# A change to a kernel

A Trainium2 kernel in raw Bass. Each change is traced through the code before it is run; then its result is given, and at the end why.

## The inputs

From the reference program:

~~~python
D_MODEL = 1024
BATCH = 1
SEQ = 512
DEPTH = 2
DEC_BATCH = 1
DEC_SEQ = 32
PAST_LEN = 256
CHUNK = 64
Q_BLOCK = 128
EPS = 1e-6
ROPE_BASE = 10000.0
F32 = jnp.float32
N_AB = DEPTH // 2
N_CD = DEPTH // 2
RET_HEADS = 4
RET_DK = 64
RET_DV = 128
SB_HEADS = 8
SB_DH = 64
BAND_HEADS = 8
BAND_DH = 64
BAND_CHUNKS = 8
BAND_WINDOW = BAND_CHUNKS * CHUNK
REL_CLIP = 128
SSD_HEADS = 8
SSD_P = 64
SSD_GROUPS = 2
SSD_N = 128
SSD_CONV = 4
SSD_INNER = SSD_HEADS * SSD_P
SSD_CONV_DIM = SSD_INNER + 2 * SSD_GROUPS * SSD_N
D_FF = 2816
RET_QK_W = RET_HEADS * RET_DK
RET_V_W = RET_HEADS * RET_DV
SB_W = SB_HEADS * SB_DH
BAND_W = BAND_HEADS * BAND_DH
AB_IN = 2 * RET_QK_W + 2 * RET_V_W + 3 * SB_W
AB_OUT = RET_V_W + SB_W
CD_IN = 3 * BAND_W + SSD_INNER + SSD_CONV_DIM + SSD_HEADS
CD_OUT = BAND_W + SSD_INNER
kernel_name = 'hybrid_streaming_encoder_step'
~~~

The reference program's inputs, by name, type and shape:

~~~text
x_prompt: float32 [1, 512, 1024]
x_sample: float32 [1, 32, 1024]
state_ret: float32 [1, 1, 4, 64, 128]
cache_sb_k: float32 [1, 1, 256, 8, 64]
cache_sb_v: float32 [1, 1, 256, 8, 64]
cache_band_k: float32 [1, 1, 256, 8, 64]
cache_band_v: float32 [1, 1, 256, 8, 64]
state_ssm: float32 [1, 1, 8, 64, 128]
state_conv: float32 [1, 1, 3, 1024]
norm_g: float32 [2, 3, 1024]
ffn_w_in: float32 [2, 2, 1024, 5632]
ffn_w_out: float32 [2, 2, 2816, 1024]
final_g: float32 [1024]
w_in_ab: float32 [1, 1024, 3072]
ret_gain: float32 [1, 512]
w_out_ab: float32 [1, 1024, 1024]
w_in_cd: float32 [1, 1024, 3080]
rel_bias: float32 [1, 8, 257]
conv_w: float32 [1, 4, 1024]
conv_b: float32 [1, 1024]
dt_bias: float32 [1, 8]
a_log: float32 [1, 8]
d_skip: float32 [1, 8]
ssd_gain: float32 [1, 512]
w_out_cd: float32 [1, 1024, 1024]
~~~

## The kernel

This version passes the check below. Parts that the changes do not touch are left out, as marked.

~~~python
from contextlib import ExitStack
import numpy as np
import concourse.bass as bass
from concourse import mybir
ALU = mybir.AluOpType
ACT = mybir.ActivationFunctionType
AXX = mybir.AxisListType.X
F32 = mybir.dt.float32
F32R = mybir.dt.float32r
P = 128
LP, LS = 512, 32
T = LP + LS
# ... lines 13 to 73 left out
def trunk(nc, ins, outs, ret_cdec):
    with ExitStack() as ctx:
# ... lines 76 to 162 left out
        pt = place("pt", [2, 512], F32, tg_at)
        bsm = place("bsm", [2, PAST + LS], F32, u_at)
        kb_t = place("kb_t", [4, PAST], F32, u_at + 10240)
        vb_n = place("vb_n", [2, 512], F32, u_at + 14336)
        assert max(ab_end, cd_end) <= nc.sbuf_usable_end, (ab_end, cd_end, nc.sbuf_usable_end)
        ps = ctx.enter_context(nc.psum_tensor("ps", [P, 8, 512], F32))
        psf = ps[:].rearrange("p b n -> p (b n)")
        def bank(b, lo=0, hi=512, r0=0, r1=P):
            return ps[r0:r1, b, lo:hi]
        def pair(b):
            return ps[:, b:b + 2, 0:HT]
        def halves(ap):
            return ap.rearrange("p (a b) -> p a b", a=2)
        def sem(name):
            return ctx.enter_context(nc.semaphore(name))
        def C(at_, n=P, r0=0, r1=P):
            return const[r0:r1, at_:at_ + n]
        x_loaded = [sem(f"x_loaded{m}") for m in range(DC)]
        par_loaded, const_loaded, tab_loaded = sem("par_loaded"), sem("const_loaded"), sem("tab_loaded")
        cache_loaded, bt_loaded, cdc_loaded = sem("cache_loaded"), sem("bt_loaded"), sem("cdc_loaded")
        raw_loaded = [sem("raw_loaded0"), sem("raw_loaded1")]
        w_high = sem("w_high")
        w_split = [sem("w_split0"), sem("w_split1")]
        prod_done = [sem("prod_done0"), sem("prod_done1")]
        evac = [sem("evac0"), sem("evac1")]
        u_high, u_ready = sem("u_high"), sem("u_ready")
        first_loaded, ones_ready, ss_part = sem("first_loaded"), sem("ones_ready"), sem("ss_part")
        sq_done, ss_added, ss_total, rms_root, rstd_ready = (
            sem("sq_done"), sem("ss_added"), sem("ss_total"), sem("rms_root"), sem("rstd_ready"))
        sil_done, glu_done, act_high, act_ready = (
            sem("sil_done"), sem("glu_done"), sem("act_high"), sem("act_ready"))
        out_done = sem("out_done")
        y_ready = sem("y_ready")
        dve_step, act_step, pool_step = sem("dve_step"), sem("act_step"), sem("pool_step")
        conv_src, tp_done, tp_free = sem("conv_src"), sem("tp_done"), sem("tp_free")
        rot_src, rot_done, rot_free, rg_ready = sem("rot_src"), sem("rot_done"), sem("rot_free"), sem("rg_ready")
        rs_done, rs_att, ro_done, ro_evac, ro_sq, ro_ss, ro_root, ret_mix, cr_ready = (
            sem("rs_done"), sem("rs_att"), sem("ro_done"), sem("ro_evac"), sem("ro_sq"), sem("ro_ss"),
            sem("ro_root"), sem("ret_mix"), sem("cr_ready"))
        kt_done, kd_ready, st_done, st_ready = sem("kt_done"), sem("kd_ready"), sem("st_done"), sem("st_ready")
        qs_ready, skv_out = sem("qs_ready"), [sem("skv_out0"), sem("skv_out1")]
        rqk_ready, half_done, half_free = sem("rqk_ready"), sem("half_done"), sem("half_free")
        z_done, sb_ln, sb_sp, sb_high, cum_done, sb_w, so_done, so_mix = (
            sem("z_done"), sem("sb_ln"), sem("sb_sp"), sem("sb_high"), sem("cum_done"), sem("sb_w"),
            sem("so_done"), sem("so_mix"))
        conv_acc, conv_out, dt_evac, dt_ln, dt_ready, dtn_done, dtn_ready, a_neg = (
            sem("conv_acc"), sem("conv_out"), sem("dt_evac"), sem("dt_ln"), sem("dt_ready"), sem("dtn_done"),
            sem("dtn_ready"), sem("a_neg"))
        z_silu = sem("z_silu")
        g_done, g_exp, cb_done, hl_ready, seg_done, seg_exp, m_ready, xw_ready, y_done, y_sum, yt_done, yz_done = (
            sem("g_done"), sem("g_exp"), sem("cb_done"), sem("hl_ready"), sem("seg_done"), sem("seg_exp"),
            sem("m_ready"), sem("xw_ready"), sem("y_done"), sem("y_sum"), sem("yt_done"), sem("yz_done"))
        s_scaled, sst_ready, sst_loaded, yss_done, y_root, ssd_mix = (
            sem("s_scaled"), sem("sst_ready"), sem("sst_loaded"), sem("yss_done"), sem("y_root"), sem("ssd_mix"))
        bq_ready = sem("bq_ready")
        bs_done, b_max, b_exp, b_norm, bp_done, bp_copied, bo_done, band_mix, bt_masked = (
            sem("bs_done"), sem("b_max"), sem("b_exp"), sem("b_norm"), sem("bp_done"), sem("bp_copied"),
            sem("bo_done"), sem("band_mix"), sem("bt_masked"))
        y_sq, conv_left = sem("y_sq"), sem("conv_left")
        stages = []
        for f in range(2):
            stages += [(ins["wf_in"][f, 0], GC, DC), (ins["wf_out"][f, 0], DC // 2, GC),
                       (ins["wf_in"][f, 1], GC, DC), (ins["wf_out"][f, 1], DC // 2, GC)]
            if f == 0:
                stages += [(ins["w_ab"], 12, DC), (ins["w_abo"][0], DC // 2, DC // 2),
                           (ins["w_abo"][1], DC // 2, DC // 2)]
        for f in range(2, 4):
            stages += [(ins["wf_in"][f, 0], GC, DC), (ins["wf_out"][f, 0], DC // 2, GC),
                       (ins["wf_in"][f, 1], GC, DC), (ins["wf_out"][f, 1], DC // 2, GC)]
            if f == 2:
                stages += [(ins["w_bv"], 2, DC), (ins["w_dt"], 1, DC), (ins["w_cd"], 10, DC),
                           (ins["w_cdo"][0], DC // 2, DC // 2), (ins["w_cdo"][1], DC // 2, DC // 2)]
        STAGE = {}
        pairs, slot = 0, [0, 0]
        for n, (arr, count, K) in enumerate(stages):
            lone = arr is ins["w_dt"]
            STAGE[n] = (pairs, slot[0], slot[1], count, K, lone)
            pairs += count
            slot = [slot[0] + count, slot[1] + (0 if lone else count)]
        FFN_STAGE = [0, 7, 11, 20]
# ... lines 243 to 251 stand in the diff
        LAST = SB_H
        def pairs_loop(eng, n, body):
            first, _, _, count, _, _ = STAGE[n]
            if count >= 2:
                with eng.Fori(0, count // 2) as i:
                    for j in range(2):
                        body(2 * i + j, (first + j) % 2, i, j)
            if count % 2:
                body(count - 1, (first + count - 1) % 2, count // 2, 0)
        ctx.enter_context(nc.allow_non_contiguous_dma(reason="small tables"))
        block = ctx.enter_context(nc.Block())
        @block.sync
        def _(sp):
            for n, (arr, count, K) in enumerate(stages):
                first, c0, c1, _, _, lone = STAGE[n]
                width = (1 if lone else 2) * K * P
                def load(i, par_, *_):
                    sp.dma_start(wraw[:, par_, 0:width], arr[i]).then_inc(raw_loaded[par_], 16)
                def load_after(i, par_, *_):
                    sp.wait_ge(w_split[1], c1 + i - 1)
                    load(i, par_)
                if n == 0:
                    sp.dma_start(wraw[:, 0, 0:K * P], arr[0][:, 0:K * P]).then_inc(first_loaded, 16)
                    for m in range(1, DC, 2):
                        sp.dma_start(x[:, m, :], ins["x"][m]).then_inc(x_loaded[m], 16)
                    sp.dma_start(wraw[:, 0, K * P:2 * K * P], arr[0][:, K * P:2 * K * P]).then_inc(raw_loaded[0], 16)
                    sp.wait_ge(x_loaded[DC - 1], 16)
                    load(1, 1)
                    with sp.Fori(1, count // 2) as it:
                        for j in range(2):
                            load_after(2 * it + j, j)
                    load_after(count - 1, (count - 1) % 2)
                elif n == CD_IN:
                    for i in range(count):
                        if i == 1:
                            sp.wait_ge(w_split[0], c0)
                        sp.wait_ge(w_split[1], c1 + max(i - 1, 0))
                        load(i, (first + i) % 2)
                else:
                    pairs_loop(sp, n, load_after)
        @block.gpsimd
        def _(pool):
            high = ctx.enter_context(pool.register("highs"))
            pool.reg_mov(high, 0)
            for n, (arr, count, K) in enumerate(stages):
                first, c0, c1, _, _, lone = STAGE[n]
                per = 1 if lone else 2
                def split(i, par_, it, j):
                    start = n == 0 and isinstance(i, int) and i == 0
                    if not start:
                        pool.wait_ge(raw_loaded[par_], 16 * ((first + j) // 2 + 1 + it))
                    for s in range(per):
                        if start:
                            pool.wait_ge((first_loaded, raw_loaded[0])[s], 16)
                        if not isinstance(i, int) or (c0, c1)[s] + i:
                            pool.wait_ge(prod_done[s], (c0, c1)[s] + i)
                        pool.reg_add(high, high, 1)
                        raw = wraw[:, par_, s * K * P:(s + 1) * K * P]
                        nc.gpsimd.tensor_scalar(wh[:, s, 0:K * P], raw, 1.0, 1.0, ALU.mult,
                                                ALU.mult).then_inc(w_high, 1)
                        pool.wait_ge(w_high, pool.snap(high))
                        nc.gpsimd.tensor_tensor(wl[:, s, 0:K * P], raw, wh[:, s, 0:K * P].bitcast(F32),
                                                ALU.subtract).then_inc(w_split[s], 1)
                if n == 0:
                    split(0, 0, 0, 0)
                    split(1, 1, 0, 1)
                    with pool.Fori(1, count // 2) as it:
                        for j in range(2):
                            split(2 * it + j, j, it, j)
                    split(count - 1, (count - 1) % 2, count // 2, 0)
                else:
                    pairs_loop(pool, n, split)
        @block.tensor
        def _(pe):
            def product(s, c, K, act_t, ready, base, k0=0, mixes=None, b0=0):
                pe.wait_ge(w_split[s], c + 1)
                if not isinstance(c, int) or c:
                    pe.wait_ge(evac[s], c)
                for k in range(K):
                    if ready is not None:
# ... lines 332 to 747 left out
            def part(n):
                m, half = n // 2, n % 2
                s, p_ = chunks[m]
                if n == 0:
                    pe.wait_ge(evac[0], c0 + 4)
                elif n == 2:
                    pe.wait_ge(half_free, HALVES_AB + 1)
                elif half and m:
                    pe.wait_ge(half_free, HALVES_AB + m + 1)
                elif m:
                    s_, q_ = chunks[m - 1]
                    pe.wait_ge(evac[s_], (c0, c1)[s_] + q_ + 1)
                half_product(s, (c0, c1)[s] + p_, DC, u, half, 4 if n == 1 else 0)
# ... lines 761 to 826 left out
            def band_s(n):
                c, t = BAND[n]
                B = 2 + 2 * (n % 2)
                if n >= 2:
                    pe.wait_ge(b_max, 2 * (n - 1))
                elif n == 0:
                    pe.wait_ge(seg_exp, 5)
                else:
                    pe.wait_ge(sst_ready, 10)
                if t < TILES:
                    w = (t + 1) * P
                    for e in range(2):
                        r = slice(64 * e, 64 * e + 64)
                        last = nc.tensor.matmul(bank(B + e, 0, w), bq_t[r, c, t * P:(t + 1) * P], bk_t[r, c, 0:w],
                                                start=True, stop=True)
                else:
                    pe.wait_ge(cdc_loaded, 64)
                    pe.wait_ge(bq_ready, 1)
                    for g in range(2):
                        for i in range(2):
                            nc.tensor.matmul(bank(B + g, 0, PAST, 64 * i, 64 * i + 64), bqz[:, 2 * g + i, :, :],
                                             kb_t[:, 2 * g + i, :], start=True, stop=True, skip_group_check=True)
                        for i in range(2):
                            last = nc.tensor.matmul(bank(B + g, PAST, PAST + LS, 64 * i, 64 * i + 64),
                                                    bqz[:, 2 * g + i, :, :], bk_t[:, 2 * g + i, LP:T],
                                                    start=True, stop=True, skip_group_check=True)
                last.then_inc(bs_done, 1)
            def band_turn(n):
                c, t = BAND[n]
                pe.wait_ge(b_norm, n + 1)
                if n:
                    pe.wait_ge(bp_copied, n)
                else:
                    pe.wait_ge(y_root, 1)
                p_ = pr[n % 2]
                for e in range(2):
                    if t < TILES:
                        for j in range(t + 1):
                            last = nc.tensor.transpose(bank(6 + e, j * P, (j + 1) * P), p_[:, e, j * P:(j + 1) * P],
                                                       C(C_ID))
                    else:
                        for j in range(3):
                            m = P if j < 2 else LS
                            last = nc.tensor.transpose(bank(6 + e, j * P, (j + 1) * P, 0, m),
                                                       p_[:, e, j * P:j * P + m], C(C_ID))
                last.then_inc(bp_done, 1)
            def band_out(n):
                c, t = BAND[n]
                pe.wait_ge(bp_copied, n + 1)
                mixed = sum(t_ >= TILES - 1 for _, t_ in BAND[:n])
                if mixed and BAND[n - 1][1] >= TILES - 1:
                    pe.wait_ge(band_mix, mixed)
                if t < TILES:
                    for j in range(t + 1):
                        for e in range(2):
                            h, b = 2 * c + e, 64 * e
                            last = nc.tensor.matmul(bank(1, t * P, (t + 1) * P, b, b + 64),
                                                    bv_n[:, j, h * 64:(h + 1) * 64], pt[:, e, j * P:(j + 1) * P],
                                                    start=(j == 0), stop=(j == t), skip_group_check=True)
                else:
                    for cc in range(4):
                        for j in range(3):
                            m = P if j < 2 else LS
                            for e in range(2):
                                h, b = 2 * cc + e, 64 * e
                                v = vb_n[:, j, h * 64:(h + 1) * 64] if j < 2 else bv_n[0:LS, 4, h * 64:(h + 1) * 64]
                                at_ = j * P + LS * (h % 4)
                                last = nc.tensor.matmul(bank(1, cc * LS, (cc + 1) * LS, b, b + 64), v,
                                                        pt[0:m, h // 4, at_:at_ + LS], start=(j == 0), stop=(j == 2),
                                                        skip_group_check=True)
                last.then_inc(bo_done, 1)
            _, o0, o1, _, KO, _ = STAGE[CD_SSD]
            def ssd_product(j):
                m, half = j // 2, j % 2
                s, c = m % 2, (o0, o1)[m % 2] + m // 2
                if half:
                    pe.wait_ge(half_free, HALVES_CD + m + 1)
                elif m == 0:
                    pe.wait_ge(evac[1], c1 + 10)
                    pe.wait_ge(ssd_mix, 4)
                else:
                    pe.wait_ge(evac[(m - 1) % 2], (o0, o1)[(m - 1) % 2] + (m - 1) // 2 + 1)
                half_product(s, c, KO, a, half, 0)
            part(0)
            part(1)
            part(2)
            pe.wait_ge(conv_out, 4)
            pe.wait_ge(evac[1], c1 + 4)
            pe.wait_ge(dtn_ready, 1)
            ssd_sums(0)
# ... lines 917 to 949 stand in the diff
                    product(s, (c0, c1)[s] + i, K, a, band_mix, 0, 4, [4, 4, 4, 5], 2)
            ffn(3, 5)
            sum_squares(6)
        @block.scalar
        def _(act):
            steps = [0]
            def link(ins_):
                steps[0] += 1
                ins_.then_inc(act_step, 1)
                act.wait_ge(act_step, steps[0])
            act.dma_start(par[:], ins["par"]).then_inc(par_loaded, 16)
            for m in range(0, DC, 2):
                act.dma_start(x[:, m, :], ins["x"][m]).then_inc(x_loaded[m], 16)
            def square(n, m, wait_x):
                wait_x()
                if n == 0:
                    if m >= 2:
                        act.wait_ge(ss_part, m - 1)
                else:
                    act.wait_ge(ss_added, (DC - 1) * (n - 1) + (max(m - 2, 1) if m >= 2 else 0))
                nc.scalar.activation(sq[:, m % 2, :], x[:, m, :], ACT.Square).then_inc(sq_done, 1)
            def root(n):
                act.wait_ge(ss_total, n + 1)
                if n:
                    act.wait_ge(rstd_ready, n)
                nc.scalar.activation(halves(rms[:]), pair(4), ACT.Sqrt, bias=par[:, P_EPS:P_EPS + 1],
                                     scale=1.0 / D).then_inc(rms_root, 1)
            def squares_after(stage, n):
                _, c0, c1, _, _, _ = STAGE[stage]
                for m in range(DC):
                    square(n, m, lambda: act.wait_ge(evac[m % 2], (c0, c1)[m % 2] + m // 2 + 1))
            def ffn(f, n):
                root(n)
                for g in range(G):
                    _, c0, _, _, _, _ = STAGE[FFN_STAGE[f] + 2 * g]
                    with act.Fori(0, GC) as i:
                        act.wait_ge(evac[0], c0 + i + 1)
                        nc.scalar.activation(sil[:], tg[:, 0, :], ACT.Silu).then_inc(sil_done, 1)
                squares_after(FFN_STAGE[f] + 3, n + 1)
            turned = [0]
            def take_turned(dst, lo):
                act.wait_ge(tp_done, turned[0] + 1)
                nc.scalar.copy(dst[:, 0:TILES, lo:lo + P], bank(6).rearrange("p (t c) -> p t c", t=TILES))
                nc.scalar.copy(dst[0:LS, 4, lo:lo + P], bank(7, 0, P, 0, LS)).then_inc(tp_free, 1)
                turned[0] += 1
            for m in range(DC):
                square(0, m, lambda: act.wait_ge(x_loaded[m], 16))
            act.dma_start(const[:], ins["const"]).then_inc(const_loaded, 16)
            act.dma_start(tab[:], ins["tab"]).then_inc(tab_loaded, 16)
            act.wait_ge(par_loaded, 16)
            ffn(0, 0)
            root(1)
            act.dma_start(s0[:], ins["s_ret"]).then_inc(cache_loaded, 16)
            for c in range(4):
                take_turned(rv_n, c * P)
            for c in range(4):
                act.wait_ge(evac[c % 2], STAGE[AB_IN][1 + c % 2] + 2 + c // 2 + 1)
                act.dma_start(outs["sv"][c], tg[:, c % 2, :]).then_inc(skv_out[c % 2], 16)
                take_turned(sv_n, c * P)
            _, c0, c1, _, _, _ = STAGE[AB_IN]
            for c in range(4):
                p_, s = 6 + c // 2, c % 2
                act.wait_ge(evac[s], (c0, c1)[s] + p_ + 1)
                nc.scalar.activation(rg[:, c, :], tg[:, s, :], ACT.Silu).then_inc(rg_ready, 1)
            RET_SEQ = [1, 3, 4, 5]
            def ret_square(h):
                act.wait_ge(ro_evac, RET_SEQ[h])
                nc.scalar.activation(rsq[:, h, 0:LP], ro[:, h, 0:LP], ACT.Square).then_inc(ro_sq, 1)
            def ret_root(h):
                act.wait_ge(ro_ss, h + 2)
                nc.scalar.activation(rsq[:, h, 0:LP], bank(4), ACT.Sqrt,
                                     bias=par[:, P_EPS:P_EPS + 1], scale=1.0 / RET_DV).then_inc(ro_root, 1)
            ret_square(0)
            act.wait_ge(ro_evac, 2)
            nc.scalar.activation(rsq[:, :, LP:T], ro[:, :, LP:T], ACT.Square).then_inc(ro_sq, 1)
            ret_square(1)
            act.wait_ge(ro_ss, 1)
            nc.scalar.activation(rsq[:, :, LP:T], bank(5, 0, P).rearrange("p (h q) -> p h q", h=RET_H), ACT.Sqrt,
                                 bias=par[:, P_EPS:P_EPS + 1], scale=1.0 / RET_DV).then_inc(ro_root, 1)
            ret_root(0)
# ... lines 1030 to 1172 left out
            for n in range(BAND_N):
                band_copy(n)
                if n + 2 < BAND_N:
# ... lines 1176 to 1196 left out
        def _(dve):
# ... lines 1198 to 1305 left out
            def part(n, half):
                s, p_ = chunks[n]
                cols_ = slice(half * HT, (half + 1) * HT)
                if p_ == 7:
                    dst, factor = tg[:, s, cols_], 1.0
                    dve.wait_ge(rg_ready, 1 + s)
                elif p_ < 10:
                    dst, factor = sq_t[:, 2 * (p_ - 8) + s, cols_], DH ** -0.5
                else:
                    dst, factor = sk_t[:, 2 * (p_ - 10) + s, cols_], 1.0
                if half:
                    dve.wait_ge(prod_done[s], count(p_, s))
                else:
                    dve.wait_ge(half_done, n + 1)
                V.scalar_tensor_tensor(dst, bank(7 - half, 0, HT), factor, rstd[:, cols_], ALU.mult,
                                       ALU.mult).then_inc(evac[s] if half else half_free, 1)
# ... lines 1322 to 1551 left out
                    dve.wait_ge(a_neg, 1)
                    V.tensor_scalar(dtda[32:40, :], dtda[0:8, :], ea[0:8, :], -1.0, ALU.mult,
                                    ALU.mult).then_inc(dt_ready, 1)
            chunks = [(s, p_) for p_ in range(4, 10) for s in range(2)]
            def part_evac(n):
                m, half = n // 2, n % 2
                s, p_ = chunks[m]
                cols_ = slice(half * HT, (half + 1) * HT)
                dst = zs[:, m, cols_] if m < 4 else (bq_t, bk_t)[m % 2][:, (m - 4) // 2, cols_]
                if half:
                    dve.wait_ge(prod_done[s], count(p_, s))
                else:
                    dve.wait_ge(half_done, HALVES_AB + m + 1)
                V.scalar_tensor_tensor(dst, bank(4 if n == 1 else 0, 0, HT),
                                       DH ** -0.5 if m >= 4 and m % 2 == 0 else 1.0, rstd[:, cols_],
                                       ALU.mult, ALU.mult).then_inc(evac[s] if half else half_free, 1)
            def heads(ap, n, width=64):
                return ap.unsqueeze(2).broadcast_to([n, SSD_H, width])
            def head_rows(ap, n=P):
                return ap[0:n, :].rearrange("p (h d) -> p h d", h=SSD_H)
            def ssd_gates(t):
                n = P if t < TILES else LS
                if t:
                    dve.wait_ge(seg_done, t)
                V.tensor_tensor(hl[0:n, :, 0:n], C(C_GT, n, 0, n).unsqueeze(1).broadcast_to([n, SSD_H, n]),
                                heads(dtn[0:n, t, 32:40], n, n), ALU.mult).then_inc(hl_ready, 1)
            def ssd_inputs(t):
                n = P if t < TILES else LS
                X3 = head_rows(xs_n[:, t, :], n)
                if t:
                    dve.wait_ge(s_scaled, t)
                    dve.wait_ge(y_done, t)
                link(V.tensor_tensor(head_rows(xd, n), X3, heads(dtn[0:n, t, 0:8], n), ALU.mult))
                dve.wait_ge(g_exp, t + 1)
                V.tensor_tensor(head_rows(xw, n), head_rows(xd, n), heads(eg[0:n, t % 2, 8:16], n),
                                ALU.mult).then_inc(xw_ready, 1)
                link(V.tensor_tensor(cbm[0:n, :, 0:n], bank(1, 256, 512, 0, n).rearrange(
                    "p (g c) -> p g c", g=2)[:, :, 0:n], C(C_LE, n, 0, n).unsqueeze(1).broadcast_to(
                    [n, SSD_G, n]), ALU.mult))
                V.tensor_tensor(head_rows(yt, n), X3, heads(par[0:n, P_DSKIP:P_DSKIP + 8], n), ALU.mult)
            def ssd_matrix(t):
                n = P if t < TILES else LS
                dve.wait_ge(seg_exp, t + 1)
                for g in range(SSD_G):
                    sg = seg[0:n, 4 * g:4 * g + 4, 0:n]
                    last = V.tensor_tensor(sg, sg, cbm[0:n, g:g + 1, 0:n].broadcast_to([n, 4, n]), ALU.mult)
                last.then_inc(m_ready, 1)
            def ssd_sum(t):
                n = P if t < TILES else LS
                S = sst[:, 0 if t < TILES else 1, :]
                dve.wait_ge(y_done, t + 1)
                if t:
                    dve.wait_ge(yt_done, t)
                link(V.tensor_tensor(head_rows(yn, n), head_rows(bank(4), n), heads(eg[0:n, t % 2, 0:8], n),
                                     ALU.mult))
                link(V.tensor_tensor(yn[0:n, :], yn[0:n, :], yt[0:n, :], ALU.add))
                V.tensor_tensor(yn[0:n, :], bank(5, 0, 512, 0, n), yn[0:n, :], ALU.add).then_inc(y_sum, 1)
                dve.wait_ge(s_scaled, t + 1)
                V.tensor_tensor(head_rows(S), head_rows(S), heads(eg[:, t % 2, 16:24], P),
                                ALU.mult).then_inc(sst_ready, 1)
                dve.wait_ge(sst_ready, 2 * t + 1)
                V.tensor_tensor(S, bank(6), S, ALU.add).then_inc(sst_ready, 1)
                dve.wait_ge(sst_ready, 2 * t + 2)
            def ssd_gate(t):
                n = P if t < TILES else LS
                dve.wait_ge(yt_done, t + 1)
                V.tensor_tensor(zs[:, :, t * P:t * P + n], bank(7).rearrange("p (c r) -> p c r", c=4)[:, :, 0:n],
                                zs[:, :, t * P:t * P + n], ALU.mult).then_inc(yz_done, 1)
            part_evac(0)
            dve.wait_ge(dtn_done, 1)
            V.tensor_copy(dtn[:, 0:TILES, :], bank(6, 0, 160).rearrange("p (t c) -> p t c", t=TILES))
            V.tensor_copy(dtn[0:LS, 4, :], bank(6, 160, 200, 0, LS)).then_inc(dtn_ready, 1)
            dve.wait_ge(dtn_ready, 1)
            ssd_gates(0)
            part_evac(1)
            dve.wait_ge(conv_out, 4)
            V.memset(sst[:, 0, :], 0.0).then_inc(sst_loaded, 1)
            part_evac(2)
            ssd_inputs(0)
            ssd_matrix(0)
# ... lines 1632 to 1657 stand in the diff
            def ssd_scale(c):
                link(V.scalar_tensor_tensor(zs[:, c, :], zs[:, c, :], par[:, P_SSD + c:P_SSD + c + 1], rms[:],
                                            ALU.mult, ALU.mult))
                link(V.tensor_scalar(a[:, c, 0, :], zs[:, c, :], 1.0, None, ALU.mult))
                V.tensor_tensor(a[:, c, 1, :], zs[:, c, :], a[:, c, 0, :].bitcast(F32),
                                ALU.subtract).then_inc(ssd_mix, 1)
            _, o0, o1, _, _, _ = STAGE[CD_SSD]
            def ssd_add(j):
                m, half = j // 2, j % 2
                s = m % 2
                cols_ = slice(half * HT, (half + 1) * HT)
                if half:
                    dve.wait_ge(prod_done[s], (o0, o1)[s] + m // 2 + 1)
                else:
                    dve.wait_ge(half_done, HALVES_CD + m + 1)
                V.scalar_tensor_tensor(x[:, m, cols_], bank(0, 0, HT), 1.0, x[:, m, cols_], ALU.mult,
                                       ALU.add).then_inc(evac[s] if half else half_free, 1)
            def band_max(n):
                c, t = BAND[n]
                B = 2 + 2 * (n % 2)
                dve.wait_ge(bs_done, n + 1)
                if n == 0:
                    dve.wait_ge(seg_done, 5)
                elif n >= 2:
                    dve.wait_ge(bp_done, n - 1)
                w = (t + 1) * P if t < TILES else PAST + LS
                for e in range(2):
                    bias = bt[:, 2 * c + e, (3 - t) * P:512] if t < TILES else bsm[:, e, :]
                    V.tensor_tensor_reduce(pr[n % 2][:, e, 0:w], bank(B + e, 0, w), bias, -1.0, 3e38,
                                           ALU.add, ALU.min, bst[:, n % 2, 0, e:e + 1]).then_inc(b_max, 1)
            def band_scale(n):
                c, t = BAND[n]
                w = (t + 1) * P if t < TILES else PAST + LS
                b = bst[:, n % 2, :, :]
                dve.wait_ge(b_exp, 2 * n + 2)
                link(V.reciprocal(b[:, 2, :], b[:, 1, :]))
                for e in range(2):
                    p_ = pr[n % 2][:, e, 0:w]
                    last = V.tensor_scalar(p_, p_, b[:, 2, e:e + 1], None, ALU.mult)
                last.then_inc(b_norm, 1)
            def band_mix_(n):
                c, t = BAND[n]
                dve.wait_ge(bo_done, n + 1)
                if t < TILES:
                    src, hi, lo = bank(1), a[:, 4 + c, 0, 0:LP], a[:, 4 + c, 1, 0:LP]
                else:
                    src = bank(1, 0, P).rearrange("p (c q) -> p c q", c=4)
                    hi, lo = a[:, 4:8, 0, LP:T], a[:, 4:8, 1, LP:T]
                link(V.tensor_scalar(hi, src, 1.0, None, ALU.mult))
                V.tensor_tensor(lo, src, hi.bitcast(F32), ALU.subtract).then_inc(band_mix, 1)
# ... lines 1708 to 1729 stand in the diff
                        last = V.tensor_copy(bqz[r, :, i, :], bq_t[r, :, LP:T])
# ... lines 1731 to 1738 stand in the diff
            inv_rms(6)
            for m in range(DC):
                V.scalar_tensor_tensor(yout[:, m, :], x[:, m, :], par[:, P_FINAL + m:P_FINAL + m + 1], rstd[:],
                                       ALU.mult, ALU.mult).then_inc(y_ready, 1)
def kernel(x_prompt, x_sample, state_ret, cache_sb_k, cache_sb_v, cache_band_k, cache_band_v,
           state_ssm, state_conv, norm_g, ffn_w_in, ffn_w_out, final_g, w_in_ab, ret_gain, w_out_ab,
           w_in_cd, rel_bias, conv_w, conv_b, dt_bias, a_log, d_skip, ssd_gain, w_out_cd):
    import concourse.bacc as bacc
    from concourse.bass_utils import run_bass_kernel_spmd
    f = lambda v: np.asarray(v)
    const, tab, ret_cdec = tables()
    def cols(v):
        return f(v).reshape(-1, P).T
    def pairs_of(w, order, K):
        w = f(w).reshape(K, P, -1, P)[:, :, order]
        w = w.reshape(K, P, len(order) // 2, 2, P).transpose(2, 1, 3, 0, 4)
        return np.ascontiguousarray(w).reshape(len(order) // 2, P, 2 * K * P)
    par = np.zeros((P, NPAR), np.float32)
    par[:, P_NORM:P_NORM + 48] = f(norm_g).reshape(6 * DC, P).T
    par[:, P_FINAL:P_FINAL + 8] = cols(final_g)
    par[:, P_RET:P_RET + 4] = cols(ret_gain)
    par[:, P_SSD:P_SSD + 4] = cols(ssd_gain)
    par[:, P_CW:P_CW + 32] = f(conv_w).reshape(TAPS * DC, P).T
    par[:, P_CB:P_CB + 8] = cols(conv_b)
    par[0:8, P_DTB] = f(dt_bias)[0]
    par[0:8, P_ALOG] = f(a_log)[0]
    par[:, P_DSKIP:P_DSKIP + 8] = f(d_skip)[0][None]
    par[:, P_EPS] = EPS
    par[:, P_EPS + 1] = 1.0
    xcat = np.concatenate([f(x_prompt)[0], f(x_sample)[0]], 0)
    wi, wo = f(ffn_w_in).reshape(4, D, 2 * FF), f(ffn_w_out).reshape(4, FF, D)
    order = [[b for j in range(g * GC, (g + 1) * GC) for b in (j, FC + j)] for g in range(G)]
    wf_in = np.stack([np.stack([pairs_of(wi[i], order[g], DC) for g in range(G)]) for i in range(4)])
    wf_out = np.stack([np.stack([pairs_of(wo[i, g * GC * P:(g + 1) * GC * P], list(range(DC)), GC)
                                 for g in range(G)]) for i in range(4)])
    ab = [4, 5, 6, 7, 20, 21, 22, 23, 0, 1, 2, 3, 8, 9, 10, 11] + list(range(12, 20))
    cd = list(range(16, 24)) + list(range(12, 16)) + [0, 4, 1, 5, 2, 6, 3, 7]
    wcd = f(w_in_cd)[0]
    w_dt = np.zeros((D, P), np.float32)
    w_dt[:, 0:SSD_H] = wcd[:, 24 * P:]
    wcdo = f(w_out_cd)[0].reshape(2, 512, D)[::-1]
    def keys_t(v):
        return np.ascontiguousarray(f(v)[0, 0].reshape(PAST, 4, P).transpose(2, 1, 0))
    def vals(v):
        return np.ascontiguousarray(f(v)[0, 0].reshape(2, P, 512).transpose(1, 0, 2))
    ext = np.pad(f(rel_bias)[0][:, 1:257], ((0, 0), (0, 383)), mode="edge")
    idx = np.arange(P)[:, None] - np.arange(512)[None, :] + 511
    arrays = {
        "x": np.ascontiguousarray(xcat.T).reshape(DC, P, T),
        "const": const, "tab": tab, "par": par,
        "wf_in": wf_in, "wf_out": wf_out,
        "w_ab": pairs_of(f(w_in_ab)[0], ab, DC),
        "w_abo": np.stack([pairs_of(f(w_out_ab)[0][512 * i:512 * i + 512], list(range(DC)), DC // 2)
                           for i in range(2)]),
        "w_bv": pairs_of(wcd[:, :24 * P], [8, 9, 10, 11], DC),
        "w_cd": pairs_of(wcd[:, :24 * P], cd, DC),
        "w_dt": np.ascontiguousarray(w_dt.reshape(DC, P, P).transpose(1, 0, 2)).reshape(1, P, DC * P),
        "w_cdo": np.stack([pairs_of(wcdo[i], list(range(DC)), DC // 2) for i in range(2)]),
        "kc": keys_t(cache_sb_k), "vc": vals(cache_sb_v), "kb": keys_t(cache_band_k), "vb": vals(cache_band_v),
        "s_ret": np.ascontiguousarray(f(state_ret)[0, 0].reshape(2, P, P).transpose(1, 0, 2)),
        "s_ssm": np.ascontiguousarray(f(state_ssm)[0, 0].transpose(2, 0, 1)).reshape(P, 512),
        "conv": np.ascontiguousarray(f(state_conv)[0, 0].reshape(3, DC, P).transpose(2, 1, 0)),
        "bias_s": np.ascontiguousarray(ext[:, idx[0:LS, P:P + PAST + LS]].reshape(2, P, PAST + LS).transpose(1, 0, 2)),
        "bias": np.ascontiguousarray(ext[:, idx].transpose(1, 0, 2)),
    }
    out_shapes = {
        "y": (DC, P, T), "sk": (4, P, T), "sv": (4, P, T), "bk": (4, P, T), "bv": (4, P, T),
        "p_ret": (P, 2, P), "s_ret": (P, 2, P), "ssm": (P, 2, 512), "conv": (P, DC, 2, 3),
    }
    nc = bacc.Bacc("TRN2", target_bir_lowering=False, num_devices=1)
    ins = {k: nc.dram_tensor("in_" + k, v.shape, F32, kind="ExternalInput").ap() for k, v in arrays.items()}
    outs = {k: nc.dram_tensor("out_" + k, v, F32, kind="ExternalOutput").ap() for k, v in out_shapes.items()}
    trunk(nc, ins, outs, ret_cdec)
    r = run_bass_kernel_spmd(nc, [{"in_" + k: v for k, v in arrays.items()}], core_ids=[0]).results[0]
    o = {k: np.asarray(r["out_" + k]) for k in out_shapes}
    y = o["y"].reshape(D, T).T
    rows = {k: o[k].reshape(512, T).T for k in ("sk", "sv", "bk", "bv")}
    def part(k, lo, hi):
        return np.ascontiguousarray(rows[k][lo:hi]).reshape(1, 1, hi - lo, 8, 64)
    def ret(v):
# ... lines 1819 to 1828 left out
~~~

## The check

Each version is built for the chip and then run in the instruction-level simulator with its race detector on. The run must end, and the outputs must be finite and agree with the reference within bounds. A version can fail by a data race, a semaphore race, a deadlock, NaN or inf, wrong values, a read of memory that it has not written, or a refusal by the build. The simulator fills memory that was never written with NaN and refuses most reads of bytes that still belong to an earlier tile.

## Change 1, to the kernel above

~~~diff
--- before.py
+++ after.py
@@ -243,9 +243,7 @@
         AB_IN, AB_RET, AB_OUT, CD_V, CD_DT, CD_IN, CD_SSD, CD_OUT = 4, 5, 6, 15, 16, 17, 18, 19
         BAND = [(c, t) for c in range(3) for t in range(TILES)] + [(3, TILES)] + [(3, t) for t in range(TILES)]
         BAND_N = len(BAND)
-        IN_AT = {0: 20, 1: 21, 2: 22, 3: 23}
-        SECOND_AT = [6, 10, 15]
-        FIRST_OUT = [p_ - 4 + sum(q < p_ for q in SECOND_AT) for p_ in range(BAND_N)]
+        FIRST_OUT = [p_ - 1 for p_ in range(BAND_N)]
         CD_CHUNKS = 12
         HALVES_AB, HALVES_CD = 10 + DC, 10 + DC + CD_CHUNKS
         HEADS = list(range(4)) + [SB_H] + list(range(4, SB_H))
@@ -917,33 +915,30 @@
             part(3)
             for t in range(TILES):
                 ssd_states(t)
-                part(3 * t + 4)
+                part(4 * t + 4)
                 ssd_out(t)
-                part(3 * t + 5)
+                part(4 * t + 5)
                 ssd_sums(t + 1)
-                part(3 * t + 6)
+                part(4 * t + 6)
                 ssd_turn(t)
+                part(4 * t + 7)
             ssd_states(TILES)
-            part(16)
+            part(20)
             ssd_out(TILES)
-            part(17)
+            part(21)
             ssd_turn(TILES)
-            part(18)
+            part(22)
+            band_s(0)
             ssd_squares()
-            band_s(0)
             band_s(1)
-            part(19)
+            part(23)
             for n in range(BAND_N):
                 band_turn(n)
-                if n in IN_AT:
-                    part(IN_AT[n])
-                else:
+                if n:
                     ssd_product(FIRST_OUT[n])
                 if n + 2 < BAND_N:
                     band_s(n + 2)
                 band_out(n)
-                if n in SECOND_AT:
-                    ssd_product(FIRST_OUT[n] + 1)
             _, c0, c1, count, K, _ = STAGE[CD_OUT]
             for i in range(count):
                 for s in range(2):
@@ -1632,26 +1627,24 @@
             part_evac(3)
             ssd_gates(1)
             for t in range(TILES):
-                part_evac(3 * t + 4)
+                part_evac(4 * t + 4)
                 ssd_sum(t)
-                part_evac(3 * t + 5)
+                part_evac(4 * t + 5)
                 ssd_inputs(t + 1)
-                part_evac(3 * t + 6)
+                part_evac(4 * t + 6)
                 ssd_matrix(t + 1)
                 if t + 2 <= TILES:
                     ssd_gates(t + 2)
+                part_evac(4 * t + 7)
                 if t == 0:
                     link(V.memset(bqz[:], 0.0))
-                if t == 1:
                     dve.wait_ge(z_silu, 4)
-                    ssd_gate(0)
-                if t:
-                    ssd_gate(t)
-            part_evac(16)
+                ssd_gate(t)
+            part_evac(20)
             ssd_sum(TILES)
-            part_evac(17)
+            part_evac(21)
             ssd_gate(TILES)
-            part_evac(18)
+            part_evac(22)
             def ssd_inverse():
                 dve.wait_ge(y_root, 1)
                 link(V.reciprocal(rms[:], rms[:]))
@@ -1708,22 +1701,21 @@
             dve.wait_ge(bt_masked, 1)
             band_max(0)
             band_max(1)
-            part_evac(19)
+            part_evac(23)
+            ssd_inverse()
             band_scale(0)
-            ssd_inverse()
+            ssd_scale(0)
             for n in range(BAND_N):
                 if n + 1 < BAND_N:
                     band_scale(n + 1)
-                if n in IN_AT:
-                    part_evac(IN_AT[n])
-                else:
+                if n < 3:
+                    ssd_scale(n + 1)
+                if n:
                     ssd_add(FIRST_OUT[n])
                 if n + 2 < BAND_N:
                     if BAND[n + 2][1] == TILES:
                         dve.wait_ge(cdc_loaded, 64)
                     band_max(n + 2)
-                if n < 4:
-                    ssd_scale(n)
                 if n == 4:
                     for i in range(2):
                         r = slice(64 * i, 64 * i + 64)
@@ -1731,8 +1723,6 @@
                     last.then_inc(bq_ready, 1)
                 if BAND[n][1] >= TILES - 1:
                     band_mix_(n)
-                if n in SECOND_AT:
-                    ssd_add(FIRST_OUT[n] + 1)
             residual(CD_OUT, 1.0, 5, 2)
             dve.wait_ge(conv_left, 32)
             ffn(3, 5)
~~~

### Trace

1. Hunks in diff order.
- Constants: `IN_AT` and `SECOND_AT` go. `FIRST_OUT = [p_ - 1 ...]` indexes `ssd_product`/`ssd_add` (PSUM bank 0, `half_done`, `half_free`, `evac`, `x`).
- TensorE, states loop: four `part` calls per `t` in place of three. Parts 20 to 23 follow the loop.
- TensorE, tail: `band_s(0)` (banks 2, 3) moves before `ssd_squares()`.
- TensorE, band loop: `ssd_product(FIRST_OUT[n])` for every `n >= 1`, and no second calls.
- VectorE, states loop: matching `part_evac` calls. The wait on `z_silu` 4 moves to `t == 0`, and `ssd_gate(t)` runs in each `t` (bank 7, `zs`, `yz_done`).
- VectorE, band loop: `ssd_inverse` goes before `band_scale(0)`, `ssd_scale(0)` before the loop, `ssd_scale(n + 1)` for `n < 3`, and `ssd_add(FIRST_OUT[n])` for `n >= 1`.

2. Coverage of the parts. TensorE runs parts 0 to 3, then `4*t+4 .. 4*t+7`: t=0 gives 4..7, t=2 gives 12..15, t=3 gives 16..19. After that come 20, 21, 22, 23. VectorE evacuates 0..3, 4..19, then 20, 21, 22, 23. With 12 chunks of two halves the total is 24, so each is made once and read once, in the same order on both engines.

3. Bank 0 between parts. `part(7)` has m=3 and half=1. It waits `half_free >= HALVES_AB + 4`, which is the increment of `part_evac(6)`. `part(8)` has m=4 and waits for `evac` of chunk 3, which `part_evac(7)` raises. On VectorE `part_evac(7)` waits `prod_done[s]`, raised by `part(7)`. Between them VectorE has `ssd_matrix(1)` and `ssd_gates(2)`, and TensorE has `ssd_turn(0)`. The turn needs `y_sum` from `ssd_sum(0)`, presumably, and that is already issued. These waits close without a cycle among the printed lines.

4. Does the earlier `z_silu` wait lose its producers? The four z chunks are m=0..3, so `zs[:, 3, :]` is finished by `part_evac(7)`. The new code issues `part_evac(7)` ahead of `dve.wait_ge(z_silu, 4)` at t=0. The data is there. Where ScalarE places its four Silu activations among its exponentials stands in left-out lines (1030 to 1172), so the order on that queue cannot be confirmed.

5. `ssd_gate(0)` at t=0 waits `yt_done` 1. TensorE issues `ssd_turn(0)` before `part(7)`, and VectorE has passed `part_evac(7)` by then. In the steady state `ssd_gate(t)` follows `ssd_turn(t)` in the same trip, and its bank 7 read waits on `yt_done`. Nothing is wrong in the printed lines.

6. Band scores moved ahead of the squares. `band_s(0)` waits `seg_exp` 5 and writes banks 2 and 3. It reads `bq_t` and `bk_t` at c=0, chunks m=4 and m=5. `part(20)` waited for the evacuation of chunk 9 and `part(22)` for that of chunk 10, so both operands are written. `band_turn(0)` waits `y_root` 1 before writing banks 6 and 7, unchanged. The exact banks of `ssd_squares` are in left-out lines. Moving `band_s(0)` removes no wait.

7. Is `ssd_inverse` before `band_scale(0)` a cycle? It waits `y_root`, which follows `ssd_squares` on TensorE. That comes after `band_s(0)` and before `band_s(1)`. VectorE reaches it after `band_max(1)` and `part_evac(23)`, all fed by TensorE without `b_norm`. No edge leads back to VectorE's `band_scale(0)`.

8. Output product indices. `BAND_N` is 12 + 1 + 4 = 17. For n=1..16, `FIRST_OUT[n]` is 0..15, and 8 output chunks times two halves is 16. `FIRST_OUT[0] = -1` is guarded by `if n:` on both engines. The counts agree.

9. When may `ssd_product(0)` start? With j=0, m=0 and half=0, its lines are `pe.wait_ge(evac[1], c1 + 10)` and `pe.wait_ge(ssd_mix, 4)`. The first is met by `part_evac(23)` (p_=9, count 10). The second needs four increments of `ssd_mix`. The printed increment is the last line of `ssd_scale(c)`, once per call, with four calls c=0..3.

10. VectorE's order for these calls:
- before the loop: `ssd_scale(0)`, so `ssd_mix` = 1;
- n=0: `band_scale(1)`, `ssd_scale(1)` gives 2, no `ssd_add`, `band_max(2)`;
- n=1: `band_scale(2)`, `ssd_scale(2)` gives 3, then `ssd_add(0)`;
- n=2: `band_scale(3)`, `ssd_scale(3)` would give 4.

So at n=1 `ssd_add(0)` stands ahead of `ssd_scale(3)`. It waits `dve.wait_ge(half_done, HALVES_CD + 1)`.

11. Can that wait be met by someone else? `HALVES_CD` is 10 + 8 + 12 = 30. The last CD part chunk (m=11) is matched by `part_evac` waiting for HALVES_AB + 12 = 18 + 12 = 30. Value 31 is therefore the first half of the output product, from `ssd_product(0)`. TensorE issues this at n=1, after `band_turn(1)`, and holds it for `ssd_mix` 4.

12. Could a left-out line supply a fourth `ssd_mix`? The former order ran `ssd_scale(0..3)` at n=0..3 and `ssd_product(0)` at n=4. The threshold of 4 matches exactly those calls, and the product reads all four chunks of `a` they write (KO = DC // 2 = 4). An extra increment would have made the threshold meaningless.

13. Is everything up to there reachable? `band_scale(2)` at n=1 needs `b_exp` 6, which follows `band_max(2)` at n=0. That needs `bs_done` 3 from `band_s(2)`, issued by TensorE at n=0 after `band_turn(0)`. `band_turn(0)` needs `b_norm` 1, from `band_scale(0)`. VectorE does arrive at `ssd_add(0)`. TensorE passes `band_out(0)` and `band_turn(1)` (`b_norm` 2) and arrives at `ssd_product(0)`. The cycle is TensorE waiting for `ssd_mix` = 4 at 3, and VectorE waiting for `half_done` = 31 at 30. Each queue is in order for these waits, so neither passes.

14. Remaining places. At n=4 the copies into `bqz` and `bq_ready`, and `band_s(12)` issued at n=10, keep their order but lie beyond the stall.

15. Weighing. The hidden ScalarE order of the Silu work is a possible earlier stall, and would also be a hang. The cycle in step 13 is certain on every schedule, because it rests on semaphore counts alone. A race from chunks evacuated earlier has no printed support. The forecast is a deadlock at band step n=1, between `ssd_product(0)` and `ssd_add(0)`.

Verdict before the run: it deadlocks (chance of passing: 3 in 100).

### Result

The version deadlocked.

~~~text
DeadlockException: Deadlock detected!
simulate(): machine quiescent with 10 timeline(s) still parked — deadlock:
  Core 0: PE waits for DVE, DVE waits for PE.
  The program has branches, so an instruction said to be still to come may never run.
  Core 0: PE is stuck at I-7737 (EventSemaphore, just before kernel.py:345): ssd_mix (Sem202) is 3 and must be >= 4. DVE I-11230 (TensorTensor, kernel.py:1655) would add 1, but comes 11 instructions after I-11216, where DVE is stuck.
  Core 0: DVE is stuck at I-11216 (TensorScalarPtr, kernel.py:1666): half_done (Sem166) is 30 and must be >= 31. PE I-7749 (Matmult, kernel.py:345) would add 1, but comes 12 instructions after I-7737, where PE is stuck; 7 more instructions would add to it.
  Core 0: PL is stuck at I-1800 (RegisterAlu, just before kernel.py:308): prod_done0 (Sem119) is 123 and must be >= 124. PE I-7778 (Matmult, kernel.py:345) would add 1, but comes 37 instructions after I-7737, where PE is stuck; 12 more instructions would add to it.
  Core 0: SP is stuck at I-11685 (FusedRegOps, just before kernel.py:267): w_split1 (Sem118) is 123 and must be >= 124. PL I-1791 (TensorTensor, kernel.py:311) adds 1 on each pass of its loop, and PL is stuck in that loop at I-1800; 13 more instructions would add to it.
  Core 0: ACT is stuck at I-9689 (Activation, ker
~~~

## Trying a fix

Step 13 already found this fault: PE sits in `ssd_product(0)` with `ssd_mix` 3 of 4, and DVE sits in `ssd_add(0)` with `half_done` 30 of 31. A repair must put all four `ssd_scale` calls ahead of `ssd_add(0)`, keeping `FIRST_OUT`.

~~~diff
--- before.py
+++ after.py
@@ -1706,9 +1706,10 @@
             band_scale(0)
             ssd_scale(0)
+            ssd_scale(1)
             for n in range(BAND_N):
                 if n + 1 < BAND_N:
                     band_scale(n + 1)
-                if n < 3:
-                    ssd_scale(n + 1)
+                if n < 2:
+                    ssd_scale(n + 2)
                 if n:
                     ssd_add(FIRST_OUT[n])
~~~

Calls 0 and 1 run before the loop, 2 at n=0 and 3 at n=1, so `ssd_mix` reaches 4 before VectorE waits in `ssd_add(0)`. The total stays four, and each call follows `ssd_inverse`. What remains is a fault beyond the old stall: a left-out placement that overlays `a`, or a hidden wait tuned to the former order. The printed counts for the later products agree, so a pass is more likely. Chance of passing: 85 in 100.

The patched version passed the check.

The run confirms that, with all four scales issued before `ssd_add(0)`, the check runs to its end with outputs in bounds; the patched version was not run on a chip. The patch cures the fault: `ssd_product(0)` keeps its threshold of 4 and the earlier output products stay. It gives up a little placement: `ssd_scale(1)` now stands ahead of `band_scale(1)`, and so ahead of the second `b_norm`; calls 2 and 3 likewise stand ahead of `band_scale(2)` and `band_scale(3)`. The printed lines show no other place to mend.

## Why change 1 failed

The deciding rule comes from the code and the message: an engine cannot reach an increment placed behind its own unmet wait. Before the change, the scales ran in trips n=0 to n=3, while `IN_AT` kept `ssd_add(0)` back until n=4. A chip would hang too (not run). The Trainium skill page on debugging hangs lists an unsatisfiable set of semaphore waits as a cause.

The trace in hindsight. The forecast was right. Steps 10 to 13 decided it, and the message confirms their values. Its "7 more instructions would add to it", printed for `half_done`, fits eight output chunks with one first half each. Step 4 rested on the left-out ScalarE lines; the run got past `dve.wait_ge(z_silu, 4)` and reached the band loop, so that order did not stall it. Step 12 inferred that no hidden line adds to `ssd_mix`; the printed value 3 settles that for this point. Step 3 guessed the wait of the hidden `ssd_turn` with "presumably", and step 6 left the banks of `ssd_squares` open; the verdict needed neither, and the patched version passed with both as they were.

To carry over. When a consumer product is moved to an earlier loop trip on two engines, count, for its first trip, the increments the other engine issues before that engine's own wait on the product; all those that the product's threshold requires from that engine must be among them.
